# A change to a kernel

A Trainium2 kernel in raw Bass. Each change is traced through the code before it is run; then its result is given, and at the end why.

## The inputs

From the reference program:

~~~python
D_MODEL = 1024
BATCH = 1
SEQ = 256
DEPTH = 2
MEM_LEN = 256
RNN_WIDTH = D_MODEL
RNN_BLOCKS = 4
RNN_BLOCK = RNN_WIDTH // RNN_BLOCKS
CONV_WIDTH = 4
LRU_C = 8.0
HEAD_DIM = 64
N_Q_HEADS = D_MODEL // HEAD_DIM
N_KV_HEADS = 2
GROUP = N_Q_HEADS // N_KV_HEADS
ATTN_WIDTH = N_Q_HEADS * HEAD_DIM
KV_WIDTH = N_KV_HEADS * HEAD_DIM
WINDOW = 128
BLOCK = 128
ROPE_THETA = 500000.0
ROT_DIM = HEAD_DIM // 4
IN_COLS = 2 * RNN_WIDTH + ATTN_WIDTH + 2 * KV_WIDTH + 2 * D_MODEL
CROSS_HEADS = 4
CROSS_HEAD_DIM = D_MODEL // CROSS_HEADS
CROSS_WIDTH = CROSS_HEADS * CROSS_HEAD_DIM
D_FF = -(-8 * D_MODEL // (3 * 256)) * 256
LN_EPS = 1e-5
DEEPNORM_ALPHA = (2 * DEPTH) ** 0.25
DEEPNORM_BETA = (8 * DEPTH) ** -0.25
NEG_INF = -1e30
DEPTH_2 = 1
GRID_W = 64
CTX_LEN = 256
MIX_W = D_MODEL
NA_HEADS = 8
NA_HEAD_DIM = 64
NA_W = NA_HEADS * NA_HEAD_DIM
NA_KH = 8
NA_KW = 16
SGU_GROUPS = 8
SGU_W = MIX_W - NA_W
SGU_GROUP_DIM = SGU_W // SGU_GROUPS
SGU_CHUNK = 128
N_GROUPS = 4
def setup_inputs(seed=0):
    out = dict(first_inputs(seed))
    for name, value in second_inputs(seed + 1).items():
        if name != "x":
            out[name + "_2"] = value
    return out
def setup_inputs(seed=0):
    import zlib
    import numpy as np
    out = dict(_drawn_inputs(seed))
    spreads = {}
    factors = {'conv_b': 6.834,
     'b_rg': 42.13,
     'b_ig': 28.933,
     'sinks': 8.0,
     'q_gain_2': 8.0,
     'k_gain_2': 8.0,
     'rpb_2': 8.0,
     'sgu_ln_2': 200.0,
     'sgu_b_2': 200.0,
     'out_gain_2': 70.4,
     'rg_b_2': 200.0,
     're_b_2': 200.0,
     'rg_w_2': 5.676,
     're_w_2': 6.408,
     'w1_2': 4.788,
     'w3_2': 4.336,
     'w2_2': 4.396}
    for name, (base, spread) in spreads.items():
        noise = np.random.default_rng([zlib.crc32(name.encode()), seed]).standard_normal(out[name].shape)
        drawn = base * np.exp(spread * noise) if base else spread * noise
        out[name] = __import__('jax').numpy.asarray(drawn.astype(out[name].dtype))
    for name, factor in factors.items():
        out[name] = (out[name] * factor).astype(out[name].dtype)
    return out
~~~

## The kernel

This version passes the check below. Parts that the changes do not touch are left out, as marked.

~~~python
from contextlib import ExitStack
import numpy as np
import concourse.bass as bass
from concourse import mybir
F = mybir.dt.float32
R = mybir.dt.float32r
ALU = mybir.AluOpType
ACT = mybir.ActivationFunctionType
AX = mybir.AxisListType
S = 256
D = 1024
DEPTH = 2
ALPHA = float((2 * DEPTH) ** 0.25)
LN_EPS = 1e-5
EPS = 1e-6
# ... lines 16 to 18 left out
NEG = -1e30
BY_PE = ((0, 1, 2), (3, 6))
BY_DVE = ((), (7, 8, 9, 4, 5, 10, 11))
RAW = 3
SPL = 3
WHOLE = ("w_rg", "w_ig")
def stream_plan(summed=None):
    plan = []
# ... lines 27 to 29 left out
    def mlp(a, a2, b, l, n, split, beside=()):
# ... lines 31 to 82 left out
NVEC = 112
class Queue:
    def __init__(self, sem):
        self.sem, self.n, self.items, self.seen = sem, 0, [], {}
    def wait(self, tokens):
        for t in tokens:
# ... lines 89 to 94 left out
            if self.seen.get(id(sem), 0) < value:
                self.seen[id(sem)] = value
                self.items.append(lambda e, sem=sem, value=value: e.wait_ge(sem, value))
    def put(self, fn, waits, inc=True):
# ... lines 99 to 106 left out
    def last(self):
        return (self.sem, self.n)
def build(nc, ins, outs):
    ctx = ExitStack()
    with ctx:
        def sb(name, shape, dt=F):
            return ctx.enter_context(nc.sbuf_tensor(name, shape, dt))
        def sem(name):
            return ctx.enter_context(nc.semaphore(name))
# ... lines 116 to 119 left out
        P0 = [sb(f"P0{k}", [128, 8, S], R) for k in "hl"]
        P1 = [sb(f"P1{k}", [128, 8, S], R) for k in "hl"]
# ... lines 122 to 127 left out
        vec = sb("vec", [128, 2 * NVEC + 66])
# ... lines 129 to 145 left out
        mid = [mid_room.enter_context(nc.sbuf_tensor("mid", [128, 14336 - 10240], F))]
        banks = [ctx.enter_context(nc.psum_tensor(f"bank{i}", [128, 512], F)) for i in range(8)]
        PE, AC, VE, GP = (Queue(sem(n)) for n in ("s_pe", "s_act", "s_dve", "s_pool"))
# ... lines 149 to 151 left out
        def arr(off, *shape):
            n = 1
            for x in shape:
                n *= x
            home, o = next((x, o) for x, o in ((end, 14336), (mid[0], 10240), (tail, 6144), (arena, 0)) if off >= o)
            v = home[:, off - o:off - o + n]
            if len(shape) == 2:
                v = v.rearrange("p (a b) -> p a b", a=shape[0])
            if len(shape) == 3:
                v = v.rearrange("p (a b c) -> p a b c", a=shape[0], b=shape[1])
            return v
# ... lines 163 to 167 left out
        def act(out, in_, func, *w, bias=0.0, scale=1.0, acc=None):
            if acc is None:
                return AC.put(lambda e: e.activation(out, in_, func, bias=bias, scale=scale), w)
            return AC.put(lambda e: e.activation(out, in_, func, bias=bias, scale=scale, accum_out=acc), w)
        def tt(out, a, b, op, *w):
            return VE.put(lambda e: e.tensor_tensor(out, a, b, op), w)
        def ts(out, a, s1, s2, op0, op1, *w):
            if s2 is None:
                return VE.put(lambda e: e.tensor_scalar(out, a, s1, None, op0), w)
            return VE.put(lambda e: e.tensor_scalar(out, a, s1, s2, op0, op1), w)
        def stt(out, a, s, b, op0, op1, *w):
            return VE.put(lambda e: e.scalar_tensor_tensor(out, a, s, b, op0, op1), w)
# ... lines 180 to 192 left out
        def load(dst, src, *w, s=None):
            q = sem(s)
            SP.wait(w)
            SP.items.append(lambda e: e.dma_start(dst, src).then_inc(q, 16))
            return (q, 16)
        def rows_of(ap, n, off=0):
            return bass.AP(ap.tensor, off, [[0, 128], [1, n]])
        def now():
            return [VE.last(), AC.last(), PE.last(), GP.last()]
        def f32(ap):
            return ap.bitcast(F)
        def mm3(out, x, w, start, stop, *waits, inc=False, skip=False):
            mm(out, x[0], w[0], start, False, *waits, skip=skip)
            mm(out, x[0], w[1], False, False, skip=skip)
            return mm(out, x[1], w[0], False, stop, inc=inc, skip=skip)
        def split(pair, src, *w, free=None, mul=None):
            hi, lo = pair
            a = act(hi, src, ACT.Copy, list(w), free, scale=1.0 if mul is None else mul)
            if mul is None:
                return tt(lo, src, f32(hi), ALU.subtract, a)
            return stt(lo, src, mul, f32(hi), ALU.mult, ALU.subtract, a)
        def part(pair, *ix):
            return [p[ix] for p in pair]
        summed = set()
        plan = stream_plan(summed)
        NU = len(plan)
        split_no, order = {}, []
        for n, u in enumerate(plan):
            if u[0] not in WHOLE and (u[0] != "w_ada_2" or n in summed):
                split_no[n] = len(order)
                order.append(n)
# ... lines 224 to 230 stand in the diff
        state = {"start": None, "half": 0, "slow": False, "dma": 0, "split": 0, "take": 0, "pace": 1, "n": 0, "hold": False}
        def here(n):
            return (s_raw[n % RAW], 16 * (n // RAW + 1))
        def emit_dma():
            while state["dma"] < NU:
                n = state["dma"]
                if n >= RAW and raw_free[n - RAW] is None:
# ... lines 238 to 242 left out
        def split_half():
            i = state["split"]
# ... lines 245 to 248 left out
            if n in summed:
                tok = modulate_half(n, f)
                state["half"] = 1 - f
                if f:
                    state["split"] += 1
                    raw_free[n] = tok
# ... lines 255 to 261 stand in the diff
                free = state["start"] if used[j] is None else spl_free[used[j]]
                used[j] = i
                slot_of[n] = (j, free)
            j, free = slot_of[n]
            c = slice(f * 1024, (f + 1) * 1024)
            tok = split([x[:, c] for x in slots[j]], raw[:, n % RAW, c], here(n), free=free)
            state["half"] = 1 - f
            if f:
                state["split"] += 1
                split_tok[n] = [split_tok[n], tok]
                raw_free[n] = tok
                emit_dma()
            else:
                split_tok[n] = tok
            return True
        def pump():
            while split_half():
                pass
        def feed(k):
            for _ in range(k):
                split_half()
# ... lines 283 to 293 left out
        def release(n, tok):
            if n in split_no:
                spl_free[split_no[n]] = tok
                if not state["slow"] and not state["hold"]:
                    pump()
            else:
                raw_free[n] = tok
                emit_dma()
# ... lines 302 to 312 left out
        bankfree = [[] for _ in range(8)]
# ... lines 314 to 320 left out
        c_vec = load(vec[:, :], ins["vecs"], s="d_vec")
# ... lines 322 to 326 left out
        c_sel = load(sel[:, :], ins["sel"], s="d_sel")
        c_pos = load(pos[:, :, :].rearrange("p a b -> p (a b)"), ins["pos"], s="d_pos")
        c_rw = load(rw[:, :, :], ins["rw"], s="d_rw")
        c_one = GP.put(lambda e: e.memset(allone[:, :], 1.0), [])
        c_mh = GP.put(lambda e: e.memset(mhalf[:, :], -0.5), [])
# ... lines 332 to 338 stand in the diff
                b = tb[(g // 4) % len(tb)]
                bank = banks[b]
                for j in range(4):
                    k = ks[g + j] - k0
                    p = tr(bank[:, j * 128:(j + 1) * 128], src[:, k * 128:(k + 1) * 128],
                           c_ident, list(w), bankfree[b], inc=(j == 3))
                ps = bank[:, :].rearrange("p (a b) -> p a b", a=4)
                k = ks[g]
                ix = (slice(None), slice(k, k + 4), slice(t * 128, (t + 1) * 128))
                if not isinstance(dst, list):
                    v = copy_by(g // 4, dst[ix], ps, p, free)
                    bankfree[b] = [v]
                    tok.append([v])
                elif scale is None:
                    v = split(part(dst, *ix), ps, p, free=free, mul=mul)
                    bankfree[b] = [v]
# ... lines 355 to 374 stand in the diff
            last = len(units) - 1
            for ui, i in ([(u, i) for i in range(len(srcs)) for u in range(last + 1)] if by_src else
                          [(u, i) for u in range(last + 1) for i in range(len(srcs))]):
                n, w, tok = units[ui]
                x, t, ready = srcs[i]
                b = bank_of(i)
                for kk in range(per):
                    k = ui * per + kk
                    m = mm3(banks[b][:, 0:cols], part(x, slice(None), k, slice(t * 128, (t + 1) * 128)),
                            part(w, slice(None), kk), k == 0, k == 7, tok,
                            ready[0] if k < 4 and len(ready) == 2 else ready,
# ... lines 386 to 398 stand in the diff
                    b = bank2[ct // 2]
                    out = banks[b][:, (ct % 2) * 256:(ct % 2) * 256 + 256]
                    for kk in range(4):
# ... lines 402 to 408 stand in the diff
                    if ct == 3:
                        release(n, m)
                    if ct % 2 == 1:
                        tick()
        def smv(off, n):
            return sm[:, off:off + n]
        L = {"lnb": None, "P1": None, "h": [[c_h[0]], [c_h[1]]]}
        def load_ln(l, which):
            return [load(lnb[:, i, :], rows_of(ins[f"ln{which}_{k}"], D, l * D), L["lnb"], s=f"d_{k}{l}{which}")
                    for i, k in enumerate("gb")]
        def ln_half(rs, t, n, bank, m):
            x = h[:, t, n * 512:(n + 1) * 512]
            r = stt(x, x, ALPHA, bank[:, :], ALU.mult, ALU.add, m, L["h"][t])
            st = sm[:, 32 + 12 * t:44 + 12 * t].rearrange("p (a b) -> p a b", a=2)
            a = VE.put(lambda e: e.bn_stats(st[:, n, :], x), [r])
            rs[(t, n)] = [r, a]
            if n == 1:
                o = 16 * t
                a = VE.put(lambda e: e.bn_aggr(smv(o, 2), st.rearrange("p a b -> p (a b)")), [rs[(t, 0)], rs[(t, 1)]])
                b = ts(smv(o + 2, 1), smv(o + 1, 1), LN_EPS, None, ALU.add, None, a)
                c = gtt(smv(o + 3, 1), smv(o + 2, 1), mhalf[:, 0:1], ALU.pow, b, c_mh)
                rs[t] = ts(h[:, t, :], h[:, t, :], smv(o, 1), smv(o + 3, 1), ALU.subtract, ALU.mult, c)
            return [r]
        def res_evac(rs, c):
            return lambda t, bank, m: ln_half(rs, t, c, bank, m)
        def ln_all(rs, done):
# ... lines 435 to 470 stand in the diff
        A = {"row": None}
        V2 = 2 * NVEC
        b_ada, ogain, qg, kg, sgb = (vec[:, V2 + a:V2 + b] for a, b in
                                     ((0, 48), (48, 56), (56, 57), (57, 58), (58, 66)))
# ... lines 475 to 497 stand in the diff
                    m = tr(banks[b2][:, 2 * j:2 * j + 2], row[:, j * 128:(j + 1) * 128], a, c_ident, bankfree[b2],
                           inc=(j == 3))
                A["row"] = m
                ps = banks[b2][:, 0:8].rearrange("p (a b) -> p a b", a=4)
                o = 4 * c if c < 4 else 32 + 4 * (c - 6)
                bb = b_ada[:, 4 * c:4 * c + 4]
                v = tt(cols[:, o:o + 4], ps[:, :, 0], bb, ALU.add, m, c_vec)
                if c < 4:
                    v = tt(cols[:, 16 + o:20 + o], ps[:, :, 1], bb, ALU.add, m)
                bankfree[b2] = [v]
                A[c] = v
                if c == 3:
                    o = cols[:, 0:32].rearrange("p (j c) -> p j c", j=2)[:, :, 8:16]
# ... lines 511 to 516 stand in the diff
            for kk in (2 * f, 2 * f + 1):
                k = r // 128 + kk
                w = raw[:, n % RAW, kk * 512:(kk + 1) * 512]
                o, f_ = sums(c), cs[:, 2 * k:2 * k + 1]
                if k == 0:
                    A["sum", c] = ts(o, w, f_, None, ALU.mult, None, here(n), c_cs, A["start", l])
                else:
                    A["sum", c] = stt(o, w, f_, o, ALU.mult, ALU.add, here(n), A["sum", c])
            return A["sum", c]
        def modulate_cols(b):
            for i, c in enumerate((7, 8, 9)):
                for q in range(4):
                    m = mm(banks[b][:, 4 * i + q:4 * i + q + 1], sums(c)[:, q * 128:(q + 1) * 128], allone[:, 0:1],
                           True, True, A["sum", c], c_one, bankfree[b], inc=(q == 3))
            v = tt(cols[:, 36:48], banks[b][:, 0:12], b_ada[:, 28:40], ALU.add, m, c_vec)
            bankfree[b] = [v]
            A["cols", 1] = ts(cols[:, 40:48], cols[:, 40:48], 1.0, None, ALU.add, None, v, A[6])
        def modulate_rows(dst, w, which, bs):
            for i, b in zip(which, bs):
# ... lines 536 to 543 left out
        A_GATE = 10240
        A_Q = 14336
        V_CW, V_CB, V_RG, V_IG, V_LAM = 0, 32, 40, 48, 56
        def softplus_setup():
            lam = [vec[:, l * NVEC + V_LAM:l * NVEC + V_LAM + 8] for l in range(2)]
            y, z, z2, p, q = (smv(100 + 16 * i, 16) for i in range(5))
            for l in range(2):
                s_ = slice(8 * l, 8 * l + 8)
# ... lines 552 to 554 left out
            v = ts(z, y, 2.0, None, ALU.add, None, a)
# ... lines 556 to 558 left out
            v = ts(p, z2, 1.0 / 19, 1.0 / 17, ALU.mult, ALU.add, v)
            for d in (15, 13, 11, 9, 7, 5, 3, 1):
                v = tt(p, p, z2, ALU.mult, v)
                v = ts(p, p, 1.0 / d, None, ALU.add, None, v)
            v = tt(p, p, z, ALU.mult, v)
            v = stt(p, p, 2.0, q, ALU.mult, ALU.add, v, m)
            a = ts(sp8[:, 0, :], p, 8.0, None, ALU.mult, None, v)
            b = ts(sp8[:, 1, :], p, -8.0, None, ALU.mult, None, v)
            return [a, b]
        def mem_setup():
            M = {}
            toks = []
            for t in range(2):
                tok, p = to_fm(ctm[:, t, :], t, range(8), memT, c_mem, tb=(5, 4))
                toks.append(tok)
# ... lines 574 to 579 stand in the diff
            qkv = arr(A_Q, 2, 1280)
            C = {}
            conv = [None] * 8
            def xr_evac(c):
                def evac(j, ps, m):
                    out = []
                    f0 = c * 4 + j * 2
                    def w(k, f):
                        return vec[:, vo + V_CW + k * 8 + f:vo + V_CW + k * 8 + f + 1]
                    for f in (f0, f0 + 1):
                        a = act(xc[:, f, :], ps[:, f - f0, :], ACT.Identity, m, phase, c_vec, scale=w(3, f),
                                bias=vec[:, vo + V_CB + f:vo + V_CB + f + 1])
                    for f in (f0, f0 + 1):
                        x, o, v = ps[:, f - f0, :], xc[:, f, :], a
                        for k in (2, 1, 0):
                            d = 3 - k
                            v = stt(o[:, d:256], x[:, 0:256 - d], w(k, f), o[:, d:256], ALU.mult, ALU.add, v, m)
                        conv[f] = v
                        out.append(v)
                    return out
                return evac
            def gr_evac(c):
                def evac(j, ps, m):
                    f = c * 4 + j * 2
                    C["gg"] = act(gg[:, f:f + 2, :], ps, ACT.Gelu_apprx_tanh, m, phase)
# ... lines 605 to 611 stand in the diff
                def evac(t, bank, m):
                    C["q"] = act(qkv[:, t, off:off + n], bank[:, 0:n], ACT.Copy, m, phase)
                    return [C["q"]]
                return evac
            src = [(P0, t, ready) for t in range(2)]
            for c in range(2):
                gemm_tm("w_in", src, lambda i, c=c: 2 * c + i, qkv_evac(c * 512, 512))
            if l == 0:
                side.append(mem_setup())
            gemm_tm("w_in", src, lambda i: i, qkv_evac(1024, 256), cols=256)
            finish_side()
            def rotate():
                k3 = qkv[:, :, 0:1152].rearrange("p t (n d) -> p t n d", d=64)
                for t in range(2):
                    x1, x2 = k3[:, t, :, 0:8], k3[:, t, :, 8:16]
                    c, s_ = (bcast_mid(rope[:, t, i, :], 18) for i in range(2))
                    tmp = [arr(A_GATE + 3072 + 144 * i, 18, 8) for i in range(4)]
                    a = tt(tmp[0], x1, c, ALU.mult, C["q"], c_rope, phase, C.get("rot"))
                    b = tt(tmp[1], x2, s_, ALU.mult, C.get("rot"))
                    a2 = tt(tmp[2], x2, c, ALU.mult, C.get("rot"))
                    b2 = tt(tmp[3], x1, s_, ALU.mult, C.get("rot"))
                    a = tt(x1, tmp[0], tmp[1], ALU.subtract, a, b, b2)
                    C["rot"] = tt(x2, tmp[2], tmp[3], ALU.add, a2, b2)
            def gates(name, dst, vb, key):
                n, w, tok = take(name, 8)
                for b4 in range(4):
# ... lines 638 to 642 left out
                    for ct in range(2):
                        f = 2 * b4 + ct
                        s_ = act(dst[:, f, :], banks[b][:, ct * 256:ct * 256 + 256], ACT.Sigmoid, m, phase,
                                 bias=vec[:, vo + vb + f:vo + vb + f + 1])
# ... lines 647 to 653 left out
            def recurrence():
                for f in range(8):
                    a1 = act(tn[:, f, :], ra[:, f, :], ACT.Tanh, C["r"], phase, c_sp,
                             scale=sp8[:, 0, 8 * l + f:8 * l + f + 1])
                    a2 = act(ra[:, f, :], ra[:, f, :], ACT.Exp, a1, scale=sp8[:, 1, 8 * l + f:8 * l + f + 1])
                    if f % 2:
                        s_ = slice(f - 1, f + 1)
# ... lines 661 to 664 left out
                for f in range(0, 8, 4):
                    s_ = slice(f, f + 4)
# ... lines 667 to 678 left out
            def gate_evac(which, c):
                def evac(t, bank, m):
                    C["sg"] = act(sg[:, which, t, c * 512:(c + 1) * 512], bank[:, :], ACT.Tanh, m, phase, C["rot"],
                                  scale=0.5)
# ... lines 683 to 695 left out
            def attention():
# ... lines 697 to 701 left out
                tok = []
# ... lines 703 to 724 left out
                def scores(i):
# ... lines 726 to 733 left out
                    ps = banks[b][:, :].rearrange("p (a b) -> p a b", a=nh)
                    s_ = Sb[i % 3].rearrange("p (a b) -> p a b", a=nh)
# ... lines 736 to 747 left out
                def turn(i):
                    s_ = Sb[i % 3]
# ... lines 750 to 793 left out
            def br_evac(which, c):
                def evac(t, bank, m):
# ... lines 796 to 803 left out
            src = [(P1, t, [C["yT"]]) for t in range(2)]
# ... lines 805 to 812 left out
            def k_evac(c):
                def evac(j, ps, m):
# ... lines 815 to 818 left out
            def v_evac(c):
                def evac(t, bank, m):
# ... lines 821 to 823 left out
            for c in range(2):
                gemm_fm("ckv_w", P0, mem, (2 * c, 2 * c + 1), k_evac(c))
            src = [(P0, t, [[m] for m in mem]) for t in range(2)]
            for c in range(2):
                gemm_tm("ckv_w", src, lambda i, c=c: 2 * c + i, v_evac(c))
            mfree = PE.last()
            finish_side()
            C["attn_end"] = now()
            src = [(P1, t, C["yfm"][t]) for t in range(2)]
            gemm_tm("w_br_attn", src, lambda i: i, br_evac(1, 0))
            def turn_merged(c):
                for t in range(2):
                    mfm[t] += to_fm(mg[:, t, :], t, range(4 * c, 4 * c + 4), P0, C[("mg", t, c)], free=mfree, mul=0.5,
                                    tb=(7 - t,))[0]
                    yield
            side.append(turn_merged(0))
            gemm_tm("w_br_attn", src, lambda i: 2 + i, br_evac(1, 1))
            finish_side()
            gb = load_ln(l, 1)
            rs = {}
# ... lines 844 to 860 stand in the diff
                    X[("q", f // 2)] = copy_by(j, qT[:, f:f + 2, :], ps, m, mend)
# ... lines 862 to 868 stand in the diff
                ptfree = [None, None]
                def scores(t, hp):
                    b = 6 + t
                    for j in range(2):
                        hd = 2 * hp + j
# ... lines 874 to 877 left out
                    ps = banks[b][:, :].rearrange("p (a b) -> p a b", a=2)
                    o = 4 * t + 2 * hp
                    v = red(mx[:, o:o + 2], ps, ALU.max, m)
                    v = ts(nm[:, o:o + 2], mx[:, o:o + 2], -0.0625, None, ALU.mult, None, v)
                    for j in range(2):
                        a = act(Pb[:, o + j, :], ps[:, j, :], ACT.Exp, v, mend, scale=0.0625,
                                bias=nm[:, o + j:o + j + 1], acc=den[:, o + j:o + j + 1])
# ... lines 885 to 899 left out
                def weigh(hd):
# ... lines 901 to 908 left out
                    ps = banks[b][:, :].rearrange("p (a b) -> p a b", a=2)
# ... lines 910 to 912 left out
                for hp in range(2):
                    for t in range(2):
                        scores(t, hp)
                        if t:
                            yield
                turn(0)
                turn(1)
                yield
                for hd in range(2, 6):
# ... lines 922 to 924 left out
                    if hd % 2:
                        yield
            at = attend()
            next(at)
            side.append(at)
            finish_side()
            gb = load_ln(l, 2)
            rs = {}
            oT = [[X[("o", hd)] for hd in range(2)], [X[("o", hd)] for hd in range(2, 4)]]
# ... lines 934 to 943 stand in the diff
            start = now()
            done = {}
            def turn_hidden(c):
                p = c % 2
                for t in range(2):
# ... lines 949 to 953 left out
                a = split(part(P1, slice(None), slice(2 * p, 2 * p + 2)),
                          banks[7][:, :].rearrange("p (a b) -> p a b", a=2), m, free=[start, done.get(("B", c - 2))])
                bankfree[7] = [a]
                done[("hT", c)] = a
            def up_chunk(c):
                units = [take(up, 4) for _ in range(2)]
                for ui, t in ((0, 0), (0, 1), (1, 0), (1, 1)):
                    b = 4 + (2 * c + t) % 3
                    n, w, tok = units[ui]
                    for kk in range(4):
                        k = ui * 4 + kk
                        m = mm3(banks[b][:, :], part(P0, slice(None), k, slice(t * 128, (t + 1) * 128)),
                                part(w, slice(None), kk), k == 0, k == 7, tok,
                                ready[t][0] if k < 4 else ready[t], bankfree[b] if k == 0 else None, inc=(kk == 3))
                    if ui == 0:
                        if t == 1 and c and ("tr", c - 1) not in done:
                            turn_hidden(c - 1)
                        if t == 1:
                            release(n, m)
# ... lines 973 to 975 left out
                    a = act(sb_[:, i, :], banks[b][:, 0:256], ACT.Silu, m, start, done.get(("hid", c - 2, t)))
                    if gate is None:
                        v = tt(hb[:, i, :], sb_[:, i, :], banks[b][:, 256:512], ALU.mult, a, done.get(("tr", c - 2)))
                    else:
                        v = stt(hb[:, i, :], sb_[:, i, :], gate(c, t), banks[b][:, 256:512], ALU.mult, ALU.mult,
                                a, done.get(("tr", c - 2)))
# ... lines 982 to 987 stand in the diff
                if ("tr", c - 1) not in done:
                    turn_hidden(c - 1)
                p = (c - 1) % 2
                n, w, tok = take(down, 2)
                for t in range(2):
                    for hf in range(2):
                        b = 2 * hf + t
                        for k in range(2):
                            m = mm3(banks[b][:, :], part(P1, slice(None), 2 * p + k, slice(t * 128, (t + 1) * 128)),
                                    part(w, slice(None), k, slice(hf * 512, (hf + 1) * 512)), c == 1 and k == 0,
                                    c == nch and k == 1, tok, done[("hT", c - 1)],
                                    bankfree[b] if c == 1 else None, inc=(k == 1))
# ... lines 1000 to 1008 stand in the diff
                up_chunk(c)
                if not paired and c:
                    down_chunk(c)
                if paired and c % 2:
                    down_chunk(c)
                    down_chunk(c + 1)
            if not paired:
                down_chunk(nch)
            L["P1"] = PE.last()
            return done
        sq = arr(4096, D)
# ... lines 1020 to 1022 left out
        ss, rs_ = smv(200, 8), smv(208, 8)
        Q = {"sq": None}
        def rms_rows(i, src, n, dst, *w):
            a = act(sq[:, 0:n], src, ACT.Square, list(w), Q["ph"], Q["sq"], acc=ss[:, i:i + 1])
            Q["sq"] = a
            v = ts(ss[:, i:i + 1], ss[:, i:i + 1], 1.0 / n, EPS, ALU.mult, ALU.add, a)
            g = gtt(rs_[:, i:i + 1], ss[:, i:i + 1], mhalf[:, 0:1], ALU.pow, v)
            return ts(dst, src, rs_[:, i:i + 1], None, ALU.mult, None, g, list(w), Q["ph"])
        hT = [to_fm(h[:, t, :], t, range(8), P0, c_h[t])[0] for t in range(2)]
        pump()
# ... lines 1033 to 1042 stand in the diff
                    for t in range(2):
                        cn.append(rms_rows(2 + t, ctxr[:, t, :], D, ctxr[:, t, :], c_ctx))
                        yield
                side.append(ctx_rows())
                c_ctxfm = []
                mid_room.close()
                cT += [mid_room.enter_context(nc.sbuf_tensor(f"cT{k}", [128, 8, S], R)) for k in "hl"]
                def ctx_fm():
                    yield
                    for t in range(2):
                        for g in range(2):
                            c_ctxfm.append(to_fm(ctxr[:, t, :], t, range(4 * g, 4 * g + 4), cT, cn[t], A["cols", 0],
                                                 scale=cols[:, 24:32], shift=cols[:, 16:24], tb=(7,),
                                                 free=C["attn_end"], tmp=arr(5120, 1024))[0])
                            yield
                            yield
                side.append(ctx_fm())
            gb = load_ln(l, 3)
            A["start", l] = now()
            done = mlp(NFC, "ffn_wi", "ffn_wo", tok, None)
            rs = {}
# ... lines 1064 to 1071 stand in the diff
        state["start"] = [L["P1"]]
        gab = lnb
        rb = smv(400, 20)
        c_rb = [load(smv(400, 4), rows_of(ins["rg_b"], 4), C["attn_end"], s="d_rb0"),
                load(smv(404, 16), rows_of(ins["re_b"], 16), C["attn_end"], s="d_rb1")]
        xs = arr(0, 2, D)
        Q["ph"] = ph
        ln_all(rs, done)
        xn, R_ = [], {}
        for t in range(2):
            x = h[:, t, :]
            v = tt(x, x, lnb[:, 0, :], ALU.mult, rs[t], gb)
            v = tt(x, x, lnb[:, 1, :], ALU.add, v)
            L["h"][t] = [v]
            L["lnb"] = v
            R_[t] = act(sq[:, :], x, ACT.Square, v, Q["sq"], acc=ss[:, t:t + 1])
            Q["sq"] = R_[t]
        feed(1)
# ... lines 1090 to 1104 left out
        Z = {}
        def rms_heads(i, bank, m, dst, gain, kcol):
            ps = bank[:, :].rearrange("p (a b) -> p a b", a=8)
# ... lines 1108 to 1130 left out
        def x_fm():
            for t in range(2):
                xT[t] += to_fm(xs[:, t, :], t, range(8), P0, xn[t], scale=cols[:, 8:16], shift=cols[:, 0:8],
                               free=ph, tb=(5, 4), tmp=arr(5120, 1024))[0]
                yield
# ... lines 1136 to 1139 left out
        def v2_evac(o):
            def evac(i, bank, m):
                Z["v"] = copy_by(i, vt[:, (i + o + 2) % 4, :], bank[:, :], m, ph, Z.get("v"))
                Z["vn"] = Z.get("vn", 0) + 1
                return [Z["v"]]
            return evac
# ... lines 1146 to 1152 stand in the diff
        bias = arr(A_GATE, 2, 8, 256)
        c_bias = load(bias, ins["bias"], cdone, s="d_bias")
        modulate_cols(2)
        for _ in x_fm():
            pass
        state["hold"] = False
        state["pace"] = 1
        xsrc = [(P0, t, xT[t]) for t in range(2)]
        gemm_tm("w_in_2", xsrc, lambda i: 2 + i, k2_evac(2), units=ku)
        gemm_tm("w_in_2", xsrc, lambda i: i, lambda i, bank, m: rms_heads(i, bank, m, qT, qg, i * 128))
        def vs_evac(i, bank, m):
            Z["vs", i] = act(vb[:, i, :], bank[:, :], ACT.Copy, m, cdone)
# ... lines 1165 to 1168 left out
        ph2 = now()
        Sb = [arr(512 * i, 512) for i in range(4)]
        PTb = [arr(2048 + 512 * i, 4, 128) for i in range(3)]
# ... lines 1172 to 1179 left out
        def attention2():
# ... lines 1181 to 1183 left out
            def scores(i):
# ... lines 1185 to 1189 left out
                s_ = Sb[i % 4]
# ... lines 1191 to 1250 left out
        def gate_stats(t):
# ... lines 1252 to 1254 left out
            b_ = ts(smv(o + 8, 1), smv(o + 7, 1), EPS, None, ALU.add, None, a)
# ... lines 1256 to 1271 left out
        def gate_u(t):
            m, free = Z["um", t]
# ... lines 1274 to 1287 left out
        yt, xfree = [[None, None], [None, None]], []
        def y_fm(t, g, b):
            yt[t][g] = to_fm(vb[:, t, :] if g else ona[:, t, :], t, range(4 * g, 4 * g + 4), P0,
                             Z["sg" if g else "na", t], scale=ogain, free=xfree[0], tmp=arr(A_GATE, 1024), tb=(b,), off=g,
                             k0=4 * g)[0][0]
# ... lines 1293 to 1313 left out
        def merge_evac(c):
            def evac(t, bank, m):
                s_ = slice(c * 512, (c + 1) * 512)
# ... lines 1317 to 1331 left out
        for t in range(2):
            fT.append(to_fm(xs[:, t, :], t, range(8), P0, xn_[t], scale=cols[:, 40:48], shift=cols[:, 32:40],
                            free=[yfree, A["cols", 1]], tmp=arr(A_GATE, 1024))[0])
# ... lines 1335 to 1359 left out
        bankfree[4] = [v]
# ... lines 1361 to 1400 left out
        for dst, pairs in ((0, ((tri, 0),)), (1, ((ones, 0), (tri, 1))), (2, ((ones, 0), (ones, 1)))):
# ... lines 1402 to 1406 left out
        bankfree[4] = [v, v1_]
        cnt, ends, begins, place = smv(96, 16), smv(112, 16), smv(128, 16), smv(144, 32)
        first, second = smv(176, 2), smv(178, 2)
        c_ = vcopy(cnt, banks[4][:, 32:48], m)
        bankfree[4] = [v, v1_, c_]
# ... lines 1412 to 1613 left out
        for q, (_, _, items) in zip(engines, saved):
# ... lines 1615 to 1643 left out
    plan = stream_plan()
# ... lines 1645 to 1655 left out
    cols = []
# ... lines 1657 to 1673 left out
    bias = np.full((8, S, S), NEG, f32)
# ... lines 1675 to 1708 left out
~~~

## The check

Each version is built for the chip and then run in the instruction-level simulator with its race detector on. The run must end, and the outputs must be finite and agree with the reference within bounds. A version can fail by a data race, a semaphore race, a deadlock, NaN or inf, wrong values, a read of memory that it has not written, or a refusal by the build. The simulator fills memory that was never written with NaN and refuses most reads of bytes that still belong to an earlier tile.

## Change 1, to the kernel above

~~~diff
--- before.py
+++ after.py
@@ -224,7 +224,7 @@
         slots = [(whs[:, i, :], wls[:, i, :]) for i in range(SPL)]
         slot_of = {}
         used = [None] * SPL
-        retired = set()
+        until = {SPL: [u[0] for u in plan].index("w1_2")}
         raw_free = [None] * NU
         spl_free = [None] * len(order)
         split_tok = {}
@@ -255,7 +255,7 @@
                     emit_dma()
                 return True
             if n not in slot_of:
-                ready_ = [j for j, x in enumerate(used) if j not in retired and (x is None or spl_free[x] is not None)]
+                ready_ = [j for j, x in enumerate(used) if n < until.get(j, NU) and (x is None or spl_free[x] is not None)]
                 if not ready_:
                     return False
                 j = min(ready_, key=lambda j: -1 if used[j] is None else used[j])
@@ -332,7 +332,7 @@
         def copy_by(i, out, in_, *w):
             return act(out, in_, ACT.Copy, *w) if i % 2 == 0 else vcopy(out, in_, *w)
         fm_tmp = [None, None]
-        def to_fm(src, t, ks, dst, *w, free=None, scale=None, shift=None, mul=None, tb=(7, 6), tmp=None, off=0, k0=0):
+        def to_fm(src, t, ks, dst, *w, free=None, scale=None, shift=None, mul=None, tb=(7, 6), tmp=None, off=0, k0=0, early=False):
             tok, todo = [], []
             for g in range(0, len(ks), 4):
                 i = (g // 4 + off) % 2
@@ -355,20 +355,26 @@
                     tok.append([v])
                 else:
                     q = tmp[:, i * 512:(i + 1) * 512].rearrange("p (a b) -> p a b", a=4)
+                    m = []
                     for j in range(4):
                         s_, b_ = scale[:, k + j:k + j + 1], (0.0 if shift is None else shift[:, k + j:k + j + 1])
-                        if i:
-                            m = ts(q[:, j, :], ps[:, j, :], s_, b_, ALU.mult, ALU.add, p, free, fm_tmp[i])
+                        if i == 0 or early:
+                            m.append(act(q[:, j, :], ps[:, j, :], ACT.Identity, p, free, fm_tmp[i], scale=s_, bias=b_))
                         else:
-                            m = act(q[:, j, :], ps[:, j, :], ACT.Identity, p, free, fm_tmp[i], scale=s_, bias=b_)
-                    bankfree[b] = [m]
-                    todo.append((i, ix, q, m))
-            for i, ix, q, m in todo:
-                v = split(part(dst, *ix), q, m, free=free)
-                fm_tmp[i] = v
-                tok.append([v])
+                            m.append(ts(q[:, j, :], ps[:, j, :], s_, b_, ALU.mult, ALU.add, p, free, fm_tmp[i]))
+                    bankfree[b] = m
+                    hi, lo = part(dst, *ix)
+                    todo.append((i, q, hi, lo, act(hi, q, ACT.Copy, m, free)))
+            def low(n):
+                i, q, hi, lo, a = todo[n]
+                fm_tmp[i] = tt(lo, q, f32(hi), ALU.subtract, a)
+                tok.append([fm_tmp[i]])
+            if early:
+                return tok, p, low
+            for n in range(len(todo)):
+                low(n)
             return tok, p
-        def gemm_tm(name, srcs, bank_of, evac, cols=512, by_src=False, units=None, keep=False, fine=False):
+        def gemm_tm(name, srcs, bank_of, evac, cols=512, by_src=False, units=None, keep=False, fine=False, mid=None):
             per = 2048 // cols
             if units is None:
                 units = [take(name, per) for _ in range(8 // per)]
@@ -386,13 +392,15 @@
                             bankfree[b] if k == 0 else None, inc=(kk == per - 1))
                     if fine and kk == 1:
                         tick()
+                    if mid and kk == 1 and ui == last and i == len(srcs) - 1:
+                        mid()
                 if ui == last:
                     bankfree[b] = evac(i, banks[b], m)
                 if i == len(srcs) - 1 and not keep:
                     release(n, m)
                 tick()
             return units
-        def gemm_fm(name, x, ready, bank2, evac):
+        def gemm_fm(name, x, ready, bank2, evac, by_unit=False):
             units = [take(name, 4) for _ in range(2)]
             for ui, (n, w, tok) in enumerate(units):
                 for ct in range(4):
@@ -402,7 +410,7 @@
                         k = ui * 4 + kk
                         m = mm3(out, part(w, slice(None), kk, slice(ct * 128, (ct + 1) * 128)),
                                 part(x, slice(None), k), k == 0 and ct % 2 == 0, k == 7,
-                                tok, ready, bankfree[b] if k == 0 else None, skip=True,
+                                tok, [r[ui] for r in ready] if by_unit else ready, bankfree[b] if k == 0 else None, skip=True,
                                 inc=(kk == 3 and ct % 2 == 1))
                     if ui == 1 and ct % 2 == 1:
                         bankfree[b] = evac(ct // 2, banks[b][:, :].rearrange("p (a b) -> p a b", a=2), m)
@@ -435,36 +443,31 @@
             p_ = {}
             for t in range(2):
                 st = sm[:, 32 + 12 * t:44 + 12 * t].rearrange("p (a b) -> p a b", a=2)
-                a = []
+                a, o = [], 16 * t
                 for n in range(2):
                     x = h[:, t, n * 512:(n + 1) * 512]
                     r = stt(x, x, ALPHA, banks[2 * n + t][:, :], ALU.mult, ALU.add, done[("acc", t, n)], L["h"][t])
                     bankfree[2 * n + t] = [r]
                     a.append(VE.put(lambda e, st=st, n=n, x=x: e.bn_stats(st[:, n, :], x), [r]))
-                o = 16 * t
+                    if t and not n:
+                        v = stt(smv(4, 1), smv(0, 1), -1.0, smv(3, 1), ALU.mult, ALU.mult, p_[0])
+                        x0 = h[:, 0, :]
+                        rs[0] = act(x0, x0, ACT.Identity, v, scale=smv(3, 1), bias=smv(4, 1))
                 a = VE.put(lambda e, o=o, st=st: e.bn_aggr(smv(o, 2), st.rearrange("p a b -> p (a b)")), [a])
                 b = ts(smv(o + 2, 1), smv(o + 1, 1), LN_EPS, None, ALU.add, None, a)
                 p_[t] = gtt(smv(o + 3, 1), smv(o + 2, 1), mhalf[:, 0:1], ALU.pow, b, c_mh)
-                if t:
-                    for u in range(2):
-                        o = 16 * u
-                        rs[u] = ts(h[:, u, :], h[:, u, :], smv(o, 1), smv(o + 3, 1), ALU.subtract, ALU.mult, p_[u])
-        def normalise(l, which, rs, gb, out, free, fm=True):
+            rs[1] = ts(h[:, 1, :], h[:, 1, :], smv(16, 1), smv(19, 1), ALU.subtract, ALU.mult, p_[1])
+        def norm_fm(l, which, t, rs, dst, free, early):
             vo = l * NVEC + 64 + 16 * (which - 1)
-            turned = [None, None]
-            out["t"] = []
-            for t in range(2 if fm else 0):
-                tok, turned[t] = to_fm(h[:, t, :], t, range(8), P0, rs[t], free=free, scale=vec[:, vo:vo + 8],
-                                       shift=vec[:, vo + 8:vo + 16], tmp=arr(5120 if which == 3 else A_Q, 1024))
-                out["t"].append(tok)
-                yield
+            return to_fm(h[:, t, :], t, range(8), dst, rs[t], free=free, scale=vec[:, vo:vo + 8],
+                         shift=vec[:, vo + 8:vo + 16], tmp=arr((4096 if which == 3 else A_Q) + 1024 * t, 1024), early=early)
+        def norm_rows(gb, rs, turned):
             for t in range(2):
                 x = h[:, t, :]
                 v = tt(x, x, lnb[:, 0, :], ALU.mult, rs[t], gb, turned[t])
                 v = tt(x, x, lnb[:, 1, :], ALU.add, v)
                 L["h"][t] = [v]
                 L["lnb"] = v
-                yield
         cs = smv(640, 16)
         c_cs = act(cs, cs, ACT.Silu, c_cond)
         cols = smv(560, 64)
@@ -475,23 +478,38 @@
         def sums(c):
             i = BY_DVE[1].index(c)
             return arr(2048 + 512 * i, 512) if i < 4 else arr(14336 + 512 * (i - 4), 512)
-        def modulate_pe(c, gen, b, b2):
-            next(gen)
+        def modulate_quarters(c, b):
             for ui in range(2):
                 n, w, tok = take("w_ada_2", 4)
                 for kk in range(4):
                     k = 4 * ui + kk
                     m = mm(banks[b][0:2, :], cs[:, 2 * k:2 * k + 2], w[:, kk, :], k == 0, k == 7, tok, c_cs,
-                           bankfree[b] if k == 0 else None, inc=(kk == 3))
-                release(n, m)
-                if ui == 0:
-                    next(gen)
+                           bankfree[b] if k == 0 else None, inc=(kk % 2 == 1))
+                    if kk == 3:
+                        release(n, m)
+                    if kk % 2:
+                        A["m"] = m
+                        yield
+        def norm_turn(l, which, rs, gb, dst, free, first, b, b2):
+            c = BY_PE[l][which - 1]
+            quarter = modulate_quarters(c, b)
+            next(quarter)
+            if first is None:
+                first = norm_fm(l, which, 0, rs, dst, free, False)
+                next(quarter)
+            else:
+                next(quarter)
+                first[2](0)
+                first[2](1)
+            second = norm_fm(l, which, 1, rs, dst, free, False)
+            for _ in quarter:
+                pass
+            m = A["m"]
             a = act(row[:, :], banks[b][0:2, :], ACT.Copy, m, A["row"])
             bankfree[b] = [a]
             state["hold"] = False
             pump()
-            for _ in gen:
-                pass
+            norm_rows(gb, rs, [first[1], second[1]])
             def turn():
                 yield
                 for j in range(4):
@@ -511,6 +529,7 @@
                     A["cols", 0] = ts(o, o, 1.0, None, ALU.add, None, [A[x] for x in range(4)])
                 yield
             side.append(turn())
+            return [first[0], second[0]]
         def modulate_half(n, f):
             c, r = plan[n][4][0][0] // 512, plan[n][2]
             l = 1
@@ -574,6 +593,7 @@
                 yield
             L["memT"], L["lnb"] = toks, p
         def mixer(l, ready, phase):
+            nonlocal P0, P1
             vo = l * NVEC
             xc, ra, gi, tn, gg = (arr(o, 8, 256) for o in (A_XC, A_RA, A_I, A_T, A_G))
             sg = arr(A_GATE, 2, 2, D)
@@ -605,7 +625,7 @@
                     return [C["gg"]]
                 return evac
             for c in range(2):
-                gemm_fm("w_in", P0, ready, (2 * c, 2 * c + 1), xr_evac(c))
+                gemm_fm("w_in", P0, ready, (2 * c, 2 * c + 1), xr_evac(c), by_unit=True)
             for c in range(2):
                 gemm_fm("w_in", P0, ready, (2 * c, 2 * c + 1), gr_evac(c))
             def qkv_evac(off, n):
@@ -844,17 +864,22 @@
             side.append(turn_merged(1))
             L["P1"] = PE.last()
             src = [(P0, t, mfm[t]) for t in range(2)]
+            free = L["P1"]
+            early = []
             gemm_tm("w_out", src, lambda i: i, res_evac(rs, 0))
             state["hold"] = True
-            gemm_tm("w_out", src, lambda i: 2 + i, res_evac(rs, 1), by_src=True)
-            return C, gb, rs
-        def cross(l, C, gb, rs):
+            gemm_tm("w_out", src, lambda i: 2 + i, res_evac(rs, 1), by_src=True,
+                    mid=lambda: early.append(norm_fm(l, 1, 0, rs, P1, free, True)))
+            P0, P1 = P1, P0
+            L["P1"] = PE.last()
+            return C, norm_turn(l, 1, rs, gb, P0, free, early[0], 4, 5)
+        def cross(l, C, xt):
             kT, v_tm = arr(6144, 8, 256), arr(8192, 2, D)
             qT, Pb = arr(0, 8, 256), arr(2048, 8, 256)
             PTb = [arr(4096 + 512 * i, 4, 128) for i in range(2)]
             X, N = {}, {}
             mend = C["attn_end"]
-            modulate_pe(BY_PE[l][0], normalise(l, 1, rs, gb, N, PE.last()), 4, 5)
+            N["t"] = xt
             def q_evac(c):
                 def evac(j, ps, m):
                     f = c * 4 + j * 2
@@ -862,7 +887,8 @@
                     return [X[("q", f // 2)]]
                 return evac
             for c in range(2):
-                gemm_fm("cq_w", P0, N["t"], (2 * c, 2 * c + 1), q_evac(c))
+                gemm_fm("cq_w", P0, N["t"], (2 * c, 2 * c + 1), q_evac(c), by_unit=True)
+            xfree = PE.last()
             den, mx, nm = smv(256, 8), smv(264, 8), smv(272, 8)
             def attend():
                 pt = {}
@@ -934,10 +960,11 @@
             src = [(P1, t, oT) for t in range(2)]
             gemm_tm("co_w", src, lambda i: i, res_evac(rs, 0))
             state["hold"] = True
-            gemm_tm("co_w", src, lambda i: 2 + i, res_evac(rs, 1), by_src=True)
+            early = []
+            gemm_tm("co_w", src, lambda i: 2 + i, res_evac(rs, 1), by_src=True,
+                    mid=lambda: early.append(norm_fm(l, 2, 0, rs, P0, xfree, True)))
             L["P1"] = PE.last()
-            modulate_pe(BY_PE[l][1], normalise(l, 2, rs, gb, N, PE.last()), 0, 1)
-            return N["t"]
+            return norm_turn(l, 2, rs, gb, P0, xfree, early[0], 0, 1)
         def mlp(nch, up, down, ready, gate, paired=False):
             hb = arr(0, 4, 256)
             sb_ = arr(1024, 4, 256)
@@ -982,6 +1009,8 @@
                     bankfree[b] = [v]
                     done[("hid", c, t)] = v
                     if t == 1:
+                        if c == nch - 1 and not paired:
+                            state["hold"] = True
                         release(n, m)
                     tick()
             def down_chunk(c):
@@ -1000,9 +1029,8 @@
                         done[("acc", t, hf)] = m
                     if t == 0 and c == nch - 1 and not paired:
                         turn_hidden(c)
+                        feed(2)
                 done[("B", c - 1)] = m
-                if c == nch and not paired:
-                    state["hold"] = True
                 release(n, m)
                 tick()
             for c in range(nch):
@@ -1033,10 +1061,10 @@
         c_sp = softplus_setup()
         c_rws = split((rwh[:, :, :], rwl[:, :, :]), rw[:, :, :], c_rw)
         for l in range(DEPTH):
-            C, gb, rs = mixer(l, hT, now())
+            C, tok = mixer(l, hT, now())
             if l == DEPTH - 1:
                 c_ctx = load(ctxr, ins["ctx"].rearrange("a (t p) d -> p (a t) d", p=128), C["attn_end"], s="d_ctx")
-            tok = cross(l, C, gb, rs)
+            tok = cross(l, C, tok)
             if l == DEPTH - 1:
                 Q["ph"] = now()
                 def ctx_rows():
@@ -1064,8 +1092,7 @@
             N = {}
             if l < DEPTH - 1:
                 ln_all(rs, done)
-                modulate_pe(BY_PE[l][2], normalise(l, 3, rs, gb, N, PE.last()), 4, 5)
-                hT = N["t"]
+                hT = norm_turn(l, 3, rs, gb, P0, PE.last(), None, 4, 5)
         ph = [L["P1"], c_ctxfm[-1], PE.last()]
         slots.append(tuple(p[:, :, :].rearrange("p a b -> p (a b)") for p in P1))
         used.append(None)
@@ -1146,7 +1173,6 @@
         state["pace"] = 10 ** 9
         ku = gemm_tm("w_in_2", csrc, lambda i: 4 + i, k2_evac(0), keep=True)
         vu = gemm_tm("w_in_2", csrc, lambda i: i, v2_evac(0), keep=True)
-        retired.add(3)
         cdone = PE.last()
         mid_room.close()
         mid[0] = mid_room.enter_context(nc.sbuf_tensor("mid2", [128, 14336 - 10240], F))
~~~

### Trace

1. Hunks in order.
- `retired` becomes `until = {3: index of "w1_2"}`; slot 3 (the `P1` pair) takes units below that index; `retired.add(3)` is removed.
- `to_fm`: the four scale/shift tokens go into a list `m`; the `hi` copy is issued inside the group loop; the `lo` subtraction is deferred to `low(n)`; `early` puts both groups on ScalarE.
- `gemm_tm` gains `mid`; `gemm_fm` gains `by_unit` (`r[ui]`).
- `ln_all`: tile 0 is normalised on ScalarE with `smv(3,1)` and the new `smv(4,1)`.
- `normalise` becomes `norm_fm` (tmp at 4096 or `A_Q`, plus 1024·t) and `norm_rows`.
- `modulate_pe` becomes `modulate_quarters` and `norm_turn`; banks 4/5 and 0/1, transposes on 7/6.
- `mixer`: early turn into `P1`, then `P0, P1 = P1, P0`.
- `cross`: `xfree`, early turn into `P0`.
- `mlp`: `hold` set earlier, `feed(2)` added.

2. `to_fm` tokens. Group g=0 uses bank 7, g=4 bank 6. `bankfree[b] = m` lists all four readers. `hi` waits on `m`, `lo` on `hi`'s token, so `lo` also follows `free`. With `early`, `tok` is returned empty and filled by `first[2](0)`, `first[2](1)` inside `norm_turn`, before `return [first[0], second[0]]`; the list is the same object, so consumers see two entries. For the repeated ks of `range(8)`, i is 0 then 1, so the two groups use different halves of tmp.

3. `fm_tmp` under deferral. Between the early call and `low`, is there another `to_fm`? Only `turn_merged(1)` could run by `tick`, on the unscaled path, which never touches `fm_tmp`. `second` follows both `low` calls and uses tmp + 1024, a separate region. Closed by the order in `norm_turn`.

4. `mid` timing. With `by_src=True` and two units the order is (0,0), (1,0), (0,1), (1,1). At (1,0) `evac` runs `ln_half(rs, 0, 1, …)` and sets `rs[0]`; `mid` fires at (1,1), kk=1, so `rs[0]` exists. The transposes write banks 7 and 6 in the middle of the group on bank 3. The Trainium skill, "PSUM — Partial Sum Buffer", states that a first matmul clears bits only in the bank holding its output, so bank 3's sum survives. The transposes wait on `bankfree[7]`, `bankfree[6]`.

5. Early write into `P1` in `mixer`. Its readers are the `w_br_attn` matmuls; `free = L["P1"] = PE.last()` is taken after them. The Trainium skill, "TensorE: Matmul & The Clock Gate", states that matmuls complete in program order, so that token covers them. `w_out` reads the old `P0`; after the swap `L["P1"] = PE.last()` covers those reads for the next writer of `P1`. Two layers give two swaps, so the names are restored before the second part. In `cross`, `xfree` follows the last `cq_w` matmul on `P0`, and `co_w` reads `P1`: ordered.

6. New tmp regions. `which` 1 and 2: 14336..16384. `qkv` holds 14336..16896 of the same home, so it fits. The old range was 14336..15360. For `sums`, index 4..6 are 14336..15872 in layer 1, written after `A["start", 1]`, taken after `cross`'s `lo` ops. `which` 3: 4096..6144, ending at the arena edge of 6144; 4096..5120 is `PTb` of `cross` and `sq`. The `PTb` readers are matmuls before `free = PE.last()`; `sq` is first used in layer 1, behind `Q["ph"] = now()`. The attention buffers' offsets are left out, so overlap with 15360..16384 cannot be tested beyond `rs[t]`, which descends from `C["attn_end"]`-later matmuls.

7. `by_unit`. `ready` is `[tok0, tok1]`, each with two groups (k 0..3, k 4..7). Unit ui reads k = 4ui..4ui+3 over all 256 columns, so it needs group ui of both tiles: `[r[ui] for r in ready]` is exactly that. For the first `hT`, the unscaled path appends `[v]` per group, same shape.

8. `ln_all`, t=1, n=0. `smv(4) = (mean·−1)·rstd` waits on `p_[0]`, which descends from `bn_aggr`, so `smv(0)` and `smv(3)` are written. `smv(4)` lies outside 0..3, 16..19 and `st` at 32..56. The activation gives x·rstd − mean·rstd, the same value. Does ScalarE's write of `h[:,0]` follow its readers? The `bn_stats` of tile 0 precede `bn_aggr`, hence `v`. `ln_all` runs twice; the second write of `smv(4)` is against the first ScalarE read a whole layer earlier, ordered through `rs[0]`, `norm_rows` and `L["h"]`. Later `ln_half` writes of `smv(3)` sit behind `L["h"][0]` likewise.

9. `modulate_quarters` yields four times (ui 0: kk 1, 3; ui 1: kk 1, 3). Two `next` calls consume unit 0, the loop consumes unit 1; `A["m"]` is the k=7 matmul, with `inc` since 3 % 2 == 1. `w_ada_2` units of these chunks are whole, released through `raw_free`. `norm_rows` waits on `first[1]`, `second[1]`, the last transposes that read `h`.

10. `hold` and `feed(2)`. At c = nch−1, t=1 the hold stops `pump` at the release of the second up unit; the first was released with a pump. Two down units remain. `feed(2)` in `down_chunk(nch−1)` splits one unit, the last down unit if not yet split; a slot is free since both up units are released. Each split waits on `here(n)` and `free`, both tokens already issued, so no cycle. The body of `take` is left out. In layer 1 `feed` may run `modulate_half`, whose tokens are `A["start", 1]`, set before `mlp`. The hold is cleared in `norm_turn` for layer 0 and at `state["hold"] = False` before `xsrc` for layer 1.

11. `until`. Slots 0..2 get `NU`. Slot 3 was closed after `vu`; it now accepts any unit before `w1_2`. Does anything use `P1` as activations meanwhile? The printed lines of that stretch name `P0` only (`x_fm`, `y_fm`, `fT`). A reuse of slot 3 waits on `spl_free[used[3]]`, the first use on `state["start"] = [L["P1"]]`. The expert `mlp` writes `P1` in `turn_hidden` with `free=[start, …]`, `start = now()` at entry. Units below `w1_2` are taken in plan order before that entry, so `PE.last()` covers their readers, and no unit from `w1_2` on can land there. Lines 1181–1313 and the routing block 1335–1613 are left out; a use of `P1` there is not shown.

12. Weighing. No printed line gives an unordered access, an unmet wait or a changed value. The riskiest new access is the extended life of slot 3 over `P1`, closed by `n < until.get(j, NU)` with `free=[start, …]` in `turn_hidden`; next is the early `hi` write into `P1`, closed by `free = L["P1"]`. The remaining exposure is a race from the widened tmp or from `P1` in unprinted lines. The forecast is a pass.

Verdict before the run: it passes the check (chance of passing: 77 in 100).

### Result

The version passed the check. It also gave the right result on a Trainium2 chip.

## Why change 1 passed

A near version failed with a data race:

~~~text
PsumBankConflict: PSUM bank conflict (core 0): DVE READ(bank7) and the earlier Activation READ(bank7) both use PSUM bank 7, partitions 0-31, and nothing orders them: the earlier instruction is Activation instruction #228 and engine DVE is only synchronized with Activation instructions through #227.
Prior Instruction I-1316 : ACT Activation wait:S[s_dve]>=293 out=[dt.float32@end_set+1024:[[2560, 128], [1, 128]]] in=[dt.float32@bank7_set:[[512, 128], [1, 128]], dt.float32@vec_set+72:[[290, 128], [1, 1]], dt.float32@vec_set+64:[[290, 128], [1, 1]], 0] func=ActivationFunctionType.Identity  update:S[s_act]++1
[cut]
~~~

From that version to this one:

~~~diff
--- before.py
+++ after.py
@@ -359,5 +359,5 @@
                     for j in range(4):
                         s_, b_ = scale[:, k + j:k + j + 1], (0.0 if shift is None else shift[:, k + j:k + j + 1])
-                        if j < 2 or early:
+                        if i == 0 or early:
                             m.append(act(q[:, j, :], ps[:, j, :], ACT.Identity, p, free, fm_tmp[i], scale=s_, bias=b_))
                         else:
~~~

The weak place is the scaled path of `to_fm`, where four instructions read one PSUM bank. The Trainium skill, "PSUM — Partial Sum Buffer", gives the rule: two engines on one bank and quadrant at once collide, reads against reads and disjoint columns included. The message applies the same rule.

`if i == 0 or early:` picks the engine per group. All four readers of a bank therefore sit on one engine, and the next transposes into that bank wait on `bankfree[b] = m`.

The near version's `if j < 2 or early:` put j = 0, 1 on ScalarE and j = 2, 3 on VectorE. Both wait only on `p, free, fm_tmp[i]`, so neither waits on the other.

I-1316 reads `bank7_set` with scale `vec_set+64` and bias `vec_set+72`, which is `vo` = 64 (layer 0, `which` 1). It writes `end_set+1024`, which is `A_Q` + 1024·t with t = 1. That is j = 0 of `second = norm_fm(l, which, 1, rs, dst, free, False)`, the first scaled call without `early`. The VectorE side is cut from the message; it is likely the `ts` of j = 2.

The unscaled path does read a bank from both engines, but `split` makes the `lo` op wait on `a`. The near version on a chip: not run.

The trace in hindsight. No step decided the case either. Step 2 traced the tokens of `to_fm` and noted that `bankfree[b] = m` lists four readers, but never asked whether those readers share an engine, which `if i == 0 or early:` ensures. Step 12 ranked slot 3 over `P1` as riskiest; the near run failed in `to_fm`.

Four steps rested on left-out lines: 6 (attention offsets against 15360..16384), 9 (whole `w_ada_2` units), 10 (`take`) and 11 (the expert `mlp` call, uses of `P1`). The pass settles these doubts only for what this run executed in the simulator, and the chip run gave right values.

To carry over. When a change touches which engine evacuates a PSUM bank, check that all readers of one bank and quadrant sit on one engine or wait on each other. Reads of disjoint columns by ScalarE and VectorE still collide.
